# Attention value products and their output copies moved one step later in the TensorE and ScalarE step loops

A Trainium2 kernel in raw Bass, reviewed for correctness before it was run.

## The reference

~~~python
import math
import jax, jax.numpy as jnp
from jax import lax
import numpy as np
D_MODEL = 1024
BATCH = 1
SEQ = 512
DEPTH = 1
CHUNK = 64
Q_BLOCK = 128
EPS = 1e-6
NEG_INF = -1e30
MLA_HEADS = 8
MLA_Q_RANK = 384
MLA_KV_RANK = 256
MLA_NOPE_DIM = 64
MLA_ROPE_DIM = 32
MLA_V_DIM = 64
ROPE_BASE = 10000.0
SWA_Q_HEADS = 16
SWA_KV_HEADS = 2
SWA_GROUP = SWA_Q_HEADS // SWA_KV_HEADS
SWA_HEAD_DIM = 64
SWA_WINDOW = 128
SWA_WINDOW_CHUNKS = SWA_WINDOW // CHUNK
REL_BUCKETS = 32
REL_MAX_DIST = 128
D_FF = 2816
N_BRANCHES = 2
IN_SIZES = (MLA_Q_RANK, MLA_KV_RANK, MLA_ROPE_DIM,
            SWA_Q_HEADS * SWA_HEAD_DIM, SWA_KV_HEADS * SWA_HEAD_DIM, SWA_KV_HEADS * SWA_HEAD_DIM)
D_IN = sum(IN_SIZES)
IN_SPLIT_POINTS = tuple(int(s) for s in np.cumsum(IN_SIZES)[:-1])
MLA_OUT = MLA_HEADS * MLA_V_DIM
SWA_OUT = SWA_Q_HEADS * SWA_HEAD_DIM
kernel_name = "chunk_causal_hybrid_mla_swa_block"
def rms_norm(x, g):
    xf = x.astype(jnp.float32)
    y = xf * lax.rsqrt(jnp.mean(xf * xf, axis=-1, keepdims=True) + EPS)
    return (y * g.astype(jnp.float32)).astype(x.dtype)
def swiglu(x, w1, w3, w2):
    return (jax.nn.silu(x @ w1) * (x @ w3)) @ w2
def rope_tables(seq_len):
    inv_freq = ROPE_BASE ** (-jnp.arange(0, MLA_ROPE_DIM, 2, dtype=jnp.float32) / MLA_ROPE_DIM)
    ang = jnp.arange(seq_len, dtype=jnp.float32)[:, None] * inv_freq[None, :]
    return jnp.cos(ang), jnp.sin(ang)
def apply_rope(x, cos, sin):
    xf = x.astype(jnp.float32)
    x1, x2 = jnp.split(xf, 2, axis=-1)
    out = jnp.concatenate([x1 * cos - x2 * sin, x2 * cos + x1 * sin], axis=-1)
    return out.astype(x.dtype)
def t5_bucket(n):
    half = REL_BUCKETS // 2
    max_exact = half // 2
    ret = jnp.where(n < 0, half, 0)
    n = jnp.abs(n)
    large = max_exact + (jnp.log(jnp.maximum(n, 1).astype(jnp.float32) / max_exact)
                         / math.log(REL_MAX_DIST / max_exact) * (half - max_exact)).astype(jnp.int32)
    large = jnp.minimum(large, half - 1)
    return ret + jnp.where(n < max_exact, n, large)
def band_rel_bias(rel_table):
    qi = jnp.arange(CHUNK, dtype=jnp.int32)[:, None]
    kk = jnp.arange(SWA_WINDOW_CHUNKS * CHUNK, dtype=jnp.int32)[None, :]
    dist = qi + (SWA_WINDOW_CHUNKS - 1) * CHUNK - kk
    bias = rel_table[t5_bucket(dist)]
    return jnp.transpose(bias, (2, 0, 1)).astype(jnp.float32)
def mla_attention(c_q, c_kv, k_pe, cos, sin, q_norm, w_uq, kv_norm, w_ukv):
    B, S, _ = c_q.shape
    q = (rms_norm(c_q, q_norm) @ w_uq).reshape(B, S, MLA_HEADS, MLA_NOPE_DIM + MLA_ROPE_DIM)
    q_nope, q_pe = q[..., :MLA_NOPE_DIM], q[..., MLA_NOPE_DIM:]
    kv = (rms_norm(c_kv, kv_norm) @ w_ukv).reshape(B, S, MLA_HEADS, MLA_NOPE_DIM + MLA_V_DIM)
    k_nope, v = kv[..., :MLA_NOPE_DIM], kv[..., MLA_NOPE_DIM:]
    q_pe = apply_rope(q_pe, cos[:, None, :], sin[:, None, :])
    k_pe = apply_rope(k_pe, cos, sin)
    scale = (MLA_NOPE_DIM + MLA_ROPE_DIM) ** -0.5
    outs = []
    for i in range(S // Q_BLOCK):
        q0, q1 = i * Q_BLOCK, (i + 1) * Q_BLOCK
        logits = (jnp.einsum('bqhd,bkhd->bhqk', q_nope[:, q0:q1], k_nope[:, :q1])
                  + jnp.einsum('bqhr,bkr->bhqk', q_pe[:, q0:q1], k_pe[:, :q1]))
        logits = logits.astype(jnp.float32) * scale
        q_chunk = jnp.arange(q0, q1) // CHUNK
        k_chunk = jnp.arange(q1) // CHUNK
        mask = k_chunk[None, :] <= q_chunk[:, None]
        logits = jnp.where(mask[None, None], logits, NEG_INF)
        p = jax.nn.softmax(logits, axis=-1).astype(v.dtype)
        outs.append(jnp.einsum('bhqk,bkhd->bqhd', p, v[:, :q1]))
    return jnp.concatenate(outs, axis=1).reshape(B, S, MLA_OUT)
def swa_attention(q, k, v, rel_bias, sinks):
    B, S, _ = q.shape
    n_chunks = S // CHUNK
    W = SWA_WINDOW_CHUNKS
    q = q.reshape(B, n_chunks, CHUNK, SWA_KV_HEADS, SWA_GROUP, SWA_HEAD_DIM)
    def band(t):
        t = t.reshape(B, n_chunks, CHUNK, SWA_KV_HEADS, SWA_HEAD_DIM)
        tp = jnp.pad(t, ((0, 0), (W - 1, 0), (0, 0), (0, 0), (0, 0)))
        return jnp.concatenate([tp[:, j:j + n_chunks] for j in range(W)], axis=2)
    kb, vb = band(k), band(v)
    logits = jnp.einsum('bcqhgd,bckhd->bchgqk', q, kb).astype(jnp.float32) * (SWA_HEAD_DIM ** -0.5)
    logits = logits + rel_bias.reshape(SWA_KV_HEADS, SWA_GROUP, CHUNK, W * CHUNK)
    key_chunk = (jnp.arange(n_chunks)[:, None]
                 + (jnp.arange(W * CHUNK) // CHUNK)[None, :] - (W - 1))
    valid = key_chunk >= 0
    logits = jnp.where(valid[None, :, None, None, None, :], logits, NEG_INF)
    sink = sinks.astype(jnp.float32).reshape(SWA_KV_HEADS, SWA_GROUP)[None, None, :, :, None, None]
    m = jnp.maximum(jnp.max(logits, axis=-1, keepdims=True), sink)
    p = jnp.exp(logits - m)
    denom = jnp.sum(p, axis=-1, keepdims=True) + jnp.exp(sink - m)
    p = (p / denom).astype(vb.dtype)
    o = jnp.einsum('bchgqk,bckhd->bcqhgd', p, vb)
    return o.reshape(B, S, SWA_OUT)
def setup_inputs(seed: int = 0) -> dict:
    key = jax.random.key(seed)
    ks = jax.random.split(key, 24)
    def dense(k, fan_in, fan_out):
        return jax.random.normal(k, (DEPTH, fan_in, fan_out), jnp.float32) * fan_in ** -0.5
    def gain(k, dim):
        return 1.0 + 0.01 * jax.random.normal(k, (DEPTH, dim), jnp.float32)
    return {
        "x": jax.random.normal(ks[0], (BATCH, SEQ, D_MODEL), jnp.float32),
        "ffn1_norm": gain(ks[1], D_MODEL),
        "ffn1_w1": dense(ks[2], D_MODEL, D_FF),
        "ffn1_w3": dense(ks[3], D_MODEL, D_FF),
        "ffn1_w2": dense(ks[4], D_FF, D_MODEL),
        "mix_norm": gain(ks[5], D_MODEL),
        "w_in": dense(ks[6], D_MODEL, D_IN),
        "mla_q_norm": gain(ks[7], MLA_Q_RANK),
        "mla_w_uq": dense(ks[8], MLA_Q_RANK, MLA_HEADS * (MLA_NOPE_DIM + MLA_ROPE_DIM)),
        "mla_kv_norm": gain(ks[9], MLA_KV_RANK),
        "mla_w_ukv": dense(ks[10], MLA_KV_RANK, MLA_HEADS * (MLA_NOPE_DIM + MLA_V_DIM)),
        "rel_table": 0.5 * jax.random.normal(ks[11], (REL_BUCKETS, SWA_Q_HEADS), jnp.float32),
        "swa_sinks": 0.5 * jax.random.normal(ks[12], (DEPTH, SWA_Q_HEADS), jnp.float32),
        "w_gate": dense(ks[13], D_MODEL, N_BRANCHES * D_MODEL),
        "w_o_mla": dense(ks[14], MLA_OUT, D_MODEL),
        "w_o_swa": dense(ks[15], SWA_OUT, D_MODEL),
        "w_out": dense(ks[16], D_MODEL, D_MODEL),
        "ffn2_norm": gain(ks[17], D_MODEL),
        "ffn2_w1": dense(ks[18], D_MODEL, D_FF),
        "ffn2_w3": dense(ks[19], D_MODEL, D_FF),
        "ffn2_w2": dense(ks[20], D_FF, D_MODEL),
        "final_norm": 1.0 + 0.01 * jax.random.normal(ks[21], (D_MODEL,), jnp.float32),
    }
def reference(x, ffn1_norm, ffn1_w1, ffn1_w3, ffn1_w2, mix_norm, w_in, mla_q_norm, mla_w_uq,
              mla_kv_norm, mla_w_ukv, rel_table, swa_sinks, w_gate, w_o_mla, w_o_swa, w_out,
              ffn2_norm, ffn2_w1, ffn2_w3, ffn2_w2, final_norm):
    S = x.shape[1]
    rel_bias = band_rel_bias(rel_table)
    cos, sin = rope_tables(S)
    for l in range(DEPTH):
        x = x + 0.5 * swiglu(rms_norm(x, ffn1_norm[l]), ffn1_w1[l], ffn1_w3[l], ffn1_w2[l])
        h = rms_norm(x, mix_norm[l])
        proj = h @ w_in[l]
        c_q, c_kv, k_pe, q_s, k_s, v_s = jnp.split(proj, IN_SPLIT_POINTS, axis=-1)
        y_mla = mla_attention(c_q, c_kv, k_pe, cos, sin, mla_q_norm[l], mla_w_uq[l],
                              mla_kv_norm[l], mla_w_ukv[l]) @ w_o_mla[l]
        y_swa = swa_attention(q_s, k_s, v_s, rel_bias, swa_sinks[l]) @ w_o_swa[l]
        g_mla, g_swa = jnp.split(jax.nn.sigmoid(h @ w_gate[l]), N_BRANCHES, axis=-1)
        x = x + (g_mla * y_mla + g_swa * y_swa) @ w_out[l]
        x = x + 0.5 * swiglu(rms_norm(x, ffn2_norm[l]), ffn2_w1[l], ffn2_w3[l], ffn2_w2[l])
    return rms_norm(x, final_norm)
_drawn_inputs = setup_inputs
def setup_inputs(seed=0):
    import zlib
    import numpy as np
    out = dict(_drawn_inputs(seed))
    spreads = {}
    factors = {'ffn1_norm': 8.0,
     'mix_norm': 8.0,
     'mla_q_norm': 22.916,
     'mla_kv_norm': 25.453,
     'swa_sinks': 8.0,
     'ffn2_norm': 47.033,
     'final_norm': 30.078,
     'rel_table': 3.924}
    for name, (base, spread) in spreads.items():
        noise = np.random.default_rng([zlib.crc32(name.encode()), seed]).standard_normal(out[name].shape)
        drawn = base * np.exp(spread * noise) if base else spread * noise
        out[name] = __import__('jax').numpy.asarray(drawn.astype(out[name].dtype))
    for name, factor in factors.items():
        out[name] = (out[name] * factor).astype(out[name].dtype)
    return out
~~~

## The kernel before

This version passed the check below.

Parts that the change does not touch are left out, as marked.

~~~python
import concourse.bass as bass
from concourse import mybir
from contextlib import ExitStack
import numpy as np
D, S, FF = 1024, 512, 2816
P = 128
KD = D // P
EPS = 1e-6
CHUNK = 64
NC = S // CHUNK
TT = S // P
NEG = -1e30
QR, KVR, ROPE, NOPE, VD = 384, 256, 32, 64, 64
MH = 8
SH, SKV, SD = 16, 2, 64
SG = SH // SKV
BUCKETS, MAX_DIST = 32, 128
BAND = 2 * CHUNK
NDIST = BAND + CHUNK - 1
PARTS = (8, 8, 6)
UNIT = 8 * P
STAGED, SPLIT = 4, 2
U_KS, U_VS, U_QS, U_LAT, U_KPE, U_UK, U_UV, U_UQ, U_GATE, U_OA, U_OB, U_OUT, U_MIX = (
    0, 1, 2, 10, 15, 16, 17, 18, 21, 37, 41, 49, 57)
G_QS, G_LAT, G_SUM, G_SPREAD, G_KPE, G_UK, G_UV, G_UQ, G_GATE, G_OA, G_OB, G_OUT, G_MIX = (
    2, (10, 11, 12, 14, 16), {"kv": 13, "q": 18}, {"kv": 15, "q": 23}, 17, 19, 24, 28, 36, 52, 60, 68, 76)
FFN_UNITS = 2 * sum(PARTS) + KD * len(PARTS)
MIX_U = MIX_G = FFN_UNITS
FFN2_U, FFN2_G = MIX_U + U_MIX, MIX_G + G_MIX
UNITS = FFN2_U + FFN_UNITS
W_STEPS, M_STEPS = NC * 2, MH * TT
STEPS = W_STEPS + M_STEPS
def fillers():
# ... lines 34 to 45 left out
    plan = [pieces[:2]]
    for todo, steps in ((pieces[2:], W_STEPS - 3), (later, STEPS - W_STEPS + 3)):
        total, spent, at = sum(cost[p[0]] for p in todo), 0, 0
        for n in range(steps):
            plan.append([])
            while at < len(todo) and (spent + cost[todo[at][0]] / 2) * steps < total * (n + 1):
                spent += cost[todo[at][0]]
                plan[-1].append(todo[at])
# ... lines 54 to 77 left out
def trunk_layer(nc, x_t, gains, ffn1_w1, ffn1_w3, ffn1_w2, ffn2_w1, ffn2_w3, ffn2_w2, w_in, w_kpe, w_uk,
# ... lines 79 to 81 left out
    ALU, ACT, AX = mybir.AluOpType, mybir.ActivationFunctionType, mybir.AxisListType
    bias_rows = nc.dram_tensor("bias_rows", [SH, CHUNK, NDIST], f32)
    with ExitStack() as ctx:
        def sb(name, shape, dt=f32, scope=ctx):
            return scope.enter_context(nc.sbuf_tensor(name, shape, dt))
        def sem(name):
            return ctx.enter_context(nc.semaphore(name))
# ... lines 89 to 137 left out
        bank = [ctx.enter_context(nc.psum_tensor(f"bank{b}", [P, S], f32)) for b in range(8)]
        O_BANK, S_BANK, T_BANK, RMS_BANK, SUM_BANK = 2, 4, 6, 6, 7
# ... lines 140 to 168 left out
        NORM_TILES = (KD, KD, KVR // P, QR // P, KD, KD)
# ... lines 170 to 175 left out
        LATENT = {"kv": (NORM_KV, (0, 1)), "q": (NORM_Q, (2, 3, 4))}
        PLAN = fillers()
        POOL_OUT = (6, 7)
        M_SCALE = float(NOPE + ROPE) ** -0.5
        FFNS = ((0, 0, 0, ffn1_w1, ffn1_w3, ffn1_w2), (FFN2_U, FFN2_G, sum(PARTS), ffn2_w1, ffn2_w3, ffn2_w2))
# ... lines 181 to 197 left out
        def m_step(n):
            m = n - W_STEPS
            return m // (2 * TT) * 2 + m % 2, m // 2 % TT
        PAIR_END = {W_STEPS + 2 * TT * (pair + 1) - 1: pair for pair in range(MH // 2)}
        block = ctx.enter_context(nc.Block())
        @block.sync
        def _(sp):
# ... lines 205 to 208 left out
            def ffn_loads(ub, w1, w3, w2):
                f0 = 0
                for nf in PARTS:
                    def up(i):
                        for j in range(2):
                            load(w1[f0 + 2 * i + j], ub + 2 * j, i)
                            if isinstance(i, int) and ub + i == 0 and j == 0:
                                sp.dma_start(x[:, 0, :], x_t[:, 0, :]).then_inc(x_in[0], 16)
                                sp.dma_start(x[:, 1, :], x_t[:, 1, :]).then_inc(x_in[1], 16)
                            load(w3[f0 + 2 * i + j], ub + 2 * j + 1, i)
                            if isinstance(i, int) and ub + i == 0 and j == 0:
                                for k in range(2, KD):
                                    sp.dma_start(x[:, k, :], x_t[:, k, :]).then_inc(x_in[k], 16)
# ... lines 222 to 267 left out
        def _(pool):
# ... lines 269 to 286 left out
            def ffn_program(fb, n, of, bring=None):
                root(of)
                for p, nf in enumerate(PARTS):
# ... lines 290 to 296 left out
                    fb += nf
                    if p == 0 and bring:
                        bring()
                clear_acc(n)
# ... lines 301 to 329 left out
            def filler(kind, t, part):
                rope_rows = slice(NOPE, NOPE + ROPE)
                if kind == "latent" and part == 1:
                    n, first = (NORM_KV, 0) if t < 2 else (NORM_Q, 2)
                    alone(acc_done, sq_base[n] + t - first + 1)
                    add_square(n, t - first)
                elif kind == "sum":
                    alone(root_ready, LATENT[part][0] + 1)
                    root(LATENT[part][0])
                elif kind == "kpe" and part == 1:
                    alone(kpe_ready, 1)
                    pool.wait_ge(kpe_step, 2)
# ... lines 342 to 349 left out
            for piece in PLAN[0]:
                filler(*piece)
            for n in range(STEPS):
                if n + 1 < W_STEPS:
                    normalise(n + 1)
                for piece in PLAN[n + 1]:
# ... lines 356 to 372 left out
        def _(act):
# ... lines 374 to 378 left out
            def split_hi(u, i=0):
                if isinstance(i, int) and u + 4 * i >= UNITS:
                    return
                act.wait_ge(staged_in[u % STAGED], 16 * (u // STAGED + 1) + 16 * i)
# ... lines 383 to 448 left out
                if k >= 2:
                    square_free(NORM_X1, k - 2)
                    square(NORM_X1, x[:, k - 2, :], k - 2)
            for k in (KD - 2, KD - 1):
                square_free(NORM_X1, k)
                square(NORM_X1, x[:, k, :], k)
            ffn_program(0, 0, 0, NORM_MIX, 1)
            u, g = MIX_U, MIX_G
            def exponentials(n):
                b = bank[S_BANK + n % 2]
                act.wait_ge(max_ready, n + 1)
                if n >= 2:
                    act.wait_ge(t_ready, n - 1)
                if n < W_STEPS:
                    nc.scalar.activation(sinkd[:, n % 2, :], sinkd[:, n % 2, :], ACT.Exp)
                    for t in range(4):
                        e = nc.scalar.activation(probs[:, n % 2, t * P:(t + 1) * P], b[:, t * P:(t + 1) * P], ACT.Exp,
                                                 bias=nmax[:, n % 2, t:t + 1], accum_out=den[:, n % 2, t:t + 1])
                    e.then_inc(exp_done, 1)
                else:
                    keys = query_keys(m_step(n)[1])
                    nc.scalar.activation(probs[:, n % 2, 0:keys], b[:, 0:keys], ACT.Exp, bias=nmax[:, n % 2, 0:1],
                                         scale=M_SCALE, accum_out=den[:, n % 2, 0:1]).then_inc(exp_done, 1)
            def read_transposed(n):
                cols = S if n < W_STEPS else query_keys(m_step(n)[1])
                act.wait_ge(t_ready, n + 1)
                if n >= 2:
                    act.wait_ge(pv_done, n - 1)
                nc.scalar.activation(probs_t[:, n % 2, 0:cols], bank[T_BANK + n % 2][:, 0:cols], ACT.Copy)\
                    .then_inc(t_read, 1)
            def read_output(n):
                if n < W_STEPS:
                    c, half = n // 2, n % 2
                    act.wait_ge(pv_done, n + 1)
                    nc.scalar.activation(qs[:, 2 * half:2 * half + 2, c, :, :],
                                         bank[O_BANK][:, half * 2 * P:(half + 1) * 2 * P]
                                         .rearrange("p (a b c) -> p a b c", a=2, b=2),
                                         ACT.Copy).then_inc(o_read, 1)
                elif n in PAIR_END:
                    pair = PAIR_END[n]
                    act.wait_ge(pv_done, n + 1)
                    nc.scalar.activation(qm[:, 2 * pair, :], bank[O_BANK][:, :], ACT.Copy)\
                        .then_inc(o_read, 1)
            def om_hi(pairs):
                for pair in pairs:
                    act.wait_ge(s_ready, STEPS)
                    act.wait_ge(o_read, W_STEPS + pair + 1)
                    nc.scalar.activation(om[:, 0, pair, :], qm[:, 2 * pair, :], ACT.Copy).then_inc(om_hi_done, 1)
            def filler(kind, t, part):
                if kind == "latent" and part == 1:
                    split_hi(u + U_LAT + t + SPLIT)
                    n, first = (NORM_KV, 0) if t < 2 else (NORM_Q, 2)
                    act.wait_ge(grp_read, g + G_LAT[t] + 1)
                    square_free(n, t - first)
                    square(n, lat[:, t, :], t - first)
                elif kind == "round":
                    act.wait_ge(grp_read, g + G_SPREAD[part] + 1)
                    for k in LATENT[part][1]:
                        nc.scalar.activation(lat_hi[:, k, :], lat[:, k, :], ACT.Copy).then_inc(lat_hi_done, 1)
                elif kind == "kpe" and part == 1:
                    split_hi(u + U_KPE + SPLIT)
                elif kind == "uk":
                    act.wait_ge(grp_read, g + G_UK + t)
                    act.wait_ge(grp_ready, g + G_UK + t + 1)
                    b = filler_bank(G_UK + t)
                    nc.scalar.activation(km[0:NOPE, 2 * t, :], b[0:NOPE, :], ACT.Copy)
                    nc.scalar.activation(km[0:NOPE, 2 * t + 1, :], b[NOPE:2 * NOPE, :], ACT.Copy).then_inc(grp_read, 1)
                    if t == 3:
                        split_hi(u + U_UK + SPLIT)
                elif kind == "uv":
                    act.wait_ge(grp_read, g + G_UV + t)
                    act.wait_ge(grp_ready, g + G_UV + t + 1)
                    nc.scalar.activation(vm[:, t, :], filler_bank(G_UV + t)[:, :], ACT.Copy).then_inc(grp_read, 1)
                    if t == 3:
                        split_hi(u + U_UV + SPLIT)
                elif kind == "uq":
                    act.wait_ge(grp_ready, g + G_UQ + t + 1)
                    nc.scalar.activation(qm[0:NOPE, t, :], filler_bank(G_UQ + t)[0:NOPE, :], ACT.Copy)\
                        .then_inc(q_nope, 1)
                    for w in range(U_UQ, U_GATE):
                        if groups_by(u + w) == g + G_UQ + t + 1:
                            split_hi(u + w + SPLIT)
                elif kind == "gate" and part == 1:
                    split_hi(u + U_GATE + t + SPLIT)
                    act.wait_ge(grp_read, g + G_GATE + t + 1)
                    nc.scalar.activation(gates[:, t // 2, t % 2, :], gates[:, t // 2, t % 2, :], ACT.Tanh,
                                         scale=0.5).then_inc(gate_tanh, 1)
            for w in range(U_LAT):
                if w == U_LAT - 1:
                    exponentials(0)
                split_hi(u + w + SPLIT)
                if w == 4:
                    act.wait_ge(vband_banked, 1)
                    for half in range(2):
                        nc.scalar.activation(vband[:, 4 * half:4 * half + 4, :].rearrange("p a b -> p (a b)"),
                                             bank[S_BANK + half][:, :], ACT.Copy).then_inc(vband_ready, 1)
            exponentials(1)
            for piece in PLAN[0]:
                filler(*piece)
            for n in range(STEPS):
                if n >= 1:
                    read_output(n - 1)
                read_transposed(n)
                if n + 2 < STEPS:
                    exponentials(n + 2)
                for piece in PLAN[n + 1]:
                    filler(*piece)
            om_hi(range(3))
            read_output(STEPS - 1)
            om_hi((3,))
            filler("gate", 2 * KD - 1, 1)
            def swa_hi(k):
                act.wait_ge(grp_ready, g + G_OA)
                nc.scalar.activation(xg_hi[:, k, :].rearrange("p (c q) -> p c q", c=NC), qs[:, k // 2, :, k % 2, :],
                                     ACT.Copy).then_inc(swa_hi_done, 1)
            for d in range(KD):
                swa_hi(d)
                if d % 2 == 1:
                    split_hi(u + U_OA + d // 2 + SPLIT)
            def ob_tiles(i):
                for j in range(4):
                    split_hi(u + U_OB + j + SPLIT, i)
                    act.wait_ge(sum_made, j + 1 + 4 * i)
                    nc.scalar.activation(summed[:, 4 * i + j, 0, :], gsum[:, j % 2, :], ACT.Copy)\
                        .then_inc(sum_hi_done, 1)
            loop(act, 2, ob_tiles)
            loop(act, 2, lambda i: down_tiles(u + U_OUT, g + G_OUT, NORM_X2, 2, i))
            ffn_program(FFN2_U, FFN2_G, sum(PARTS), NORM_OUT, None)
            act.wait_ge(rms_banked, spread_at[NORM_OUT])
            nc.scalar.activation(rms[:, :], bank[RMS_BANK][:, :], ACT.Copy).then_inc(rms_ready, 1)
        @block.vector
        def _(dve):
            def split_lo(u, i=0):
                if isinstance(i, int) and u + 4 * i >= UNITS:
                    return
                dve.wait_ge(hi_done, u + 1 + 4 * i)
                nc.vector.tensor_tensor(w_lo[:, u % SPLIT, :], staged[:, u % STAGED, :],
                                        w_hi[:, u % SPLIT, :].bitcast(f32), ALU.subtract).then_inc(lo_done, 1)
            def scale_lo(layer, t, i=0):
                k = 4 * i + t
                dve.wait_ge(xg_hi_done, KD * layer + t + 1 + 4 * i)
                nc.vector.scalar_tensor_tensor(out=xg_lo[:, k, :], in0=x[:, k, :],
                                               scalar=gain[:, layer * KD + k, :],
                                               in1=xg_hi[:, k, :].bitcast(f32), op0=ALU.mult, op1=ALU.subtract)\
                    .then_inc(xg_ready, 1)
            def variance(n, b, signal):
                dve.wait_ge(*summed_at[n])
                nc.vector.tensor_scalar(var[:, :], b[:, 0:TT], 1.0 / norm_width[n], EPS, ALU.mult, ALU.add)\
                    .then_inc(signal, 1)
            def rstd_columns(n):
                step = 3 * n
                def done(ins):
                    nonlocal step
                    ins.then_inc(rstd_step, 1)
                    step += 1
                    dve.wait_ge(rstd_step, step)
                dve.wait_ge(root_ready, n + 1)
                if n == 0:
                    dve.wait_ge(table_in, 1)
                done(nc.vector.tensor_tensor(corr[:, :], rstd[:, :], rstd[:, :], ALU.mult))
                done(nc.vector.scalar_tensor_tensor(out=corr[:, :], in0=corr[:, :], scalar=-0.5, in1=var[:, :],
                                                    op0=ALU.mult, op1=ALU.mult))
                done(nc.vector.scalar_tensor_tensor(out=rstd[:, :], in0=corr[:, :], scalar=1.5, in1=rstd[:, :],
                                                    op0=ALU.add, op1=ALU.mult))
                nc.vector.tensor_tensor(diag[:, :, :], idn[:, :].unsqueeze(1).to_broadcast([P, TT, P]),
                                        rstd[:, :].unsqueeze(2).to_broadcast([P, TT, P]), ALU.mult)\
                    .then_inc(diag_ready, 1)
            def read_rms(n):
                dve.wait_ge(rms_banked, spread_at[n])
                nc.vector.tensor_copy(rms[:, :], bank[RMS_BANK][:, :]).then_inc(rms_ready, 1)
                dve.wait_ge(rms_ready, spread_at[n])
            def read_a(g, j, i):
                dve.wait_ge(grp_ready, g + 1 + 4 * i)
                nc.vector.tensor_tensor(a_rms[:, j, :], bank[g % 4][:, :], rms[:, :], ALU.mult).then_inc(grp_read, 1)
            def finish_silu(f, j, i):
                dve.wait_ge(tanh_done, f + 1 + 2 * i)
                nc.vector.scalar_tensor_tensor(out=silu[:, j, :], in0=silu[:, j, :], scalar=1.0, in1=a_rms[:, j, :],
                                               op0=ALU.add, op1=ALU.mult).then_inc(silu_step, 1)
                dve.wait_ge(silu_step, 2 * f + 1 + 4 * i)
                nc.vector.tensor_tensor(silu[:, j, :], silu[:, j, :], rms[:, :], ALU.mult).then_inc(silu_step, 1)
            def read_b(g, f, j, i):
                dve.wait_ge(grp_ready, g + 1 + 4 * i)
                dve.wait_ge(silu_step, 2 * f + 2 + 4 * i)
                wait_past(dve, h_ready, f - 1 + 2 * i)
                nc.vector.tensor_tensor(hid[:, j, :], bank[g % 4][:, :], silu[:, j, :], ALU.mult).then_inc(grp_read, 1)
            def up_tile(u, g, f, j, i):
                read_a(g, j, i)
                split_lo(u + SPLIT, i)
                finish_silu(f, j, i)
                read_b(g + 1, f, j, i)
                split_lo(u + 1 + SPLIT, i)
            def down_tiles(u, g, factor, layer, i):
                for j in range(4):
                    k = 4 * i + j
                    dve.wait_ge(grp_ready, g + j + 1 + 4 * i)
                    nc.vector.scalar_tensor_tensor(out=x[:, k, :], in0=bank[(g + j) % 4][:, :], scalar=factor,
                                                   in1=x[:, k, :], op0=ALU.mult, op1=ALU.add).then_inc(grp_read, 1)
                    split_lo(u + j + SPLIT, i)
                    if layer is not None:
                        scale_lo(layer, j, i)
            def ffn_program(u, g, fb, layer, n, bring=None):
                for p, nf in enumerate(PARTS):
# ... lines 651 to 689 left out
            def scores(n):
# ... lines 691 to 696 left out
                if n >= 2:
                    dve.wait_ge(exp_done, n - 1)
                if n < W_STEPS:
                    c, half = n // 2, n % 2
                    tiles = b[:, :].rearrange("p (t k) -> p t k", t=4)
# ... lines 702 to 718 left out
            def normalise(n):
# ... lines 720 to 723 left out
                dve.wait_ge(exp_done, n + 1)
                if n < W_STEPS:
                    if n >= 2:
                        dve.wait_ge(swa_probs, n - 1)
                    done(nc.vector.tensor_tensor(den[:, n % 2, :], den[:, n % 2, :], sinkd[:, n % 2, :], ALU.add))
                    nc.vector.reciprocal(rden[:, n % 2, :], den[:, n % 2, :]).then_inc(swa_rden, 1)
                else:
                    keys = query_keys(m_step(n)[1])
                    if n < W_STEPS + 2:
                        dve.wait_ge(swa_probs, n - 1)
                    done(nc.vector.reciprocal(rden[:, n % 2, 0:1], den[:, n % 2, 0:1]))
# ... lines 735 to 741 left out
            def filler(kind, t, part):
                if kind == "latent" and part == 1:
                    gg = g + G_LAT[t]
                    dve.wait_ge(grp_ready, gg + 1)
# ... lines 746 to 764 left out
                elif kind == "rest":
                    for k in LATENT[part][1]:
                        dve.wait_ge(lat_hi_done, k + 1)
                        nc.vector.tensor_tensor(lat_lo[:, k, :], lat[:, k, :], lat_hi[:, k, :].bitcast(f32),
                                                ALU.subtract).then_inc(lat_ready, 1)
                elif kind == "kpe" and part == 1:
                    gg = g + G_KPE
                    dve.wait_ge(grp_ready, gg + 1)
# ... lines 773 to 780 left out
                elif kind == "uk":
# ... lines 782 to 784 left out
                    for h in range(max(2 * t, 1), 2 * t + 2):
                        nc.vector.tensor_copy(km[NOPE:NOPE + ROPE, h, :], km[NOPE:NOPE + ROPE, 0, :])\
                            .then_inc(kpe_ready, 1)
                elif kind == "uv" and t == 3:
                    split_lo(u + U_UV + SPLIT)
                elif kind == "uq":
# ... lines 791 to 803 left out
                    for w in range(U_UQ, U_GATE):
                        if groups_by(u + w) == gg + 1:
                            split_lo(u + w + SPLIT)
                elif kind == "gate" and part == 1:
                    gg = g + G_GATE + t
                    dve.wait_ge(grp_ready, gg + 1)
# ... lines 810 to 845 left out
            for piece in PLAN[0]:
                filler(*piece)
            for n in range(STEPS):
                if n + 1 < STEPS:
                    normalise(n + 1)
                if n + 2 < STEPS:
                    scores(n + 2)
                for piece in PLAN[n + 1]:
# ... lines 854 to 895 left out
        def _(pe):
# ... lines 897 to 914 left out
            def pair_product(u, g, src, nk, i=0, arrive=None):
                for half in range(2):
                    for j in range(2):
# ... lines 918 to 920 left out
                        for k in range(half * nk // 2, (half + 1) * nk // 2):
                            if arrive and j == 0:
                                pe.wait_ge(arrive[0], arrive[1] + k + 1)
                            last = three(bank[(g + j) % 4][:, :], slice(k * P, (k + 1) * P), u + j, *src(k),
# ... lines 925 to 973 left out
            def scores(n):
# ... lines 975 to 978 left out
                else:
                    pe.wait_ge(exp_done, n - 1)
                if n < W_STEPS:
                    c, half = n // 2, n % 2
                    for j in range(2):
# ... lines 984 to 1009 left out
                if w == U_LAT - 2:
                    scores(0)
            def transposes(n):
                b = bank[T_BANK + n % 2]
                if n < W_STEPS:
                    pe.wait_ge(swa_probs, n + 1)
                else:
                    pe.wait_ge(mla_probs, n - W_STEPS + 1)
                if n >= 2:
                    pe.wait_ge(t_read, n - 1)
                for t in range(4 if n < W_STEPS else m_step(n)[1] + 1):
                    to = (t % 2) * 2 + t // 2 if n < W_STEPS else t
                    last = nc.tensor.transpose(b[:, to * P:(to + 1) * P], probs[:, n % 2, t * P:(t + 1) * P], idn[:, :])
                last.then_inc(t_ready, 1)
            def swa_values(n):
                half = n % 2
                pe.wait_ge(t_read, n + 1)
                if n >= 2:
                    pe.wait_ge(o_read, n - 1)
                for h in range(SKV):
                    rows = slice(h * SD, (h + 1) * SD)
                    last = nc.tensor.matmul(bank[O_BANK][rows, half * 2 * P:(half + 1) * 2 * P], vband[:, n // 2, rows],
                                            probs_t[:, n % 2, h * 2 * P:(h + 1) * 2 * P], start=True, stop=True)
                last.then_inc(pv_done, 1)
            def mla_values(n):
                h, i = m_step(n)
                pe.wait_ge(t_read, n + 2)
                if i == 0:
                    pe.wait_ge(o_read, W_STEPS + h // 2)
                    pe.wait_ge(grp_read, g + G_UV + TT)
                for t in range(i + 1):
                    for head in (h, h + 1):
                        rows = slice((head - h) * VD, (head - h + 1) * VD)
                        e = nc.tensor.matmul(bank[O_BANK][rows, norm_rows(i)],
                                             vm[:, t, head * VD:(head + 1) * VD],
                                             probs_t[:, (n + head - h) % 2, norm_rows(t)],
                                             start=t == 0, stop=t == i)
                        if t == i:
                            e.then_inc(pv_done, 1)
            def latent(t):
                return lat_hi[:, t, :], lat_lo[:, t, :]
            def next_bank(r):
                pe.wait_ge(grp_read, g + r - 2)
                return filler_bank(r)
            def half_product(uu, r, half, width=P):
                if half == 0:
                    unit_ready(uu)
                    next_bank(r)
                for k in range(4 * half, 4 * half + 4):
                    last = three(filler_bank(r)[0:width, :], slice(k * width, (k + 1) * width), uu, *from_x(k),
                                 k == 0, k == KD - 1)
                if half == 1:
                    last.then_inc(grp_ready, 1)
            def filler(kind, t, part):
                if kind == "latent":
                    half_product(u + U_LAT + t, G_LAT[t], part)
                elif kind == "kpe":
                    half_product(u + U_KPE, G_KPE, part, 2 * ROPE)
                elif kind == "gate":
                    half_product(u + U_GATE + t, G_GATE + t, part)
                elif kind == "sum":
                    sum_squares(LATENT[part][0], next_bank(G_SUM[part]), grp_ready)
                elif kind == "spread":
                    spread_rms(LATENT[part][0], next_bank(G_SPREAD[part]), grp_ready)
                elif kind == "uk":
                    unit_ready(u + U_UK)
                    o = next_bank(G_UK + t)[:, :]
                    pe.wait_ge(lat_ready, 2)
                    for k in range(2):
                        last = three(o, slice((2 * t + k) * P, (2 * t + k + 1) * P), u + U_UK, *latent(k),
                                     k == 0, k == 1)
                    last.then_inc(grp_ready, 1)
                elif kind == "uv":
                    unit_ready(u + U_UV)
                    slot = (u + U_UV) % SPLIT
                    o = next_bank(G_UV + t)[:, :]
                    for k in range(2):
                        vh, vl = (w[:, slot, k * S:(k + 1) * S] for w in (w_hi, w_lo))
                        ch, cl = (v[:, k, norm_rows(t)] for v in (lat_hi, lat_lo))
                        nc.tensor.matmul(o, ch, vh, start=k == 0, stop=False)
                        nc.tensor.matmul(o, ch, vl, start=False, stop=False)
                        last = nc.tensor.matmul(o, cl, vh, start=False, stop=k == 1)
                    last.then_inc(grp_ready, 1)
                elif kind == "uq":
                    o = next_bank(G_UQ + t)[:, :]
                    pe.wait_ge(lat_ready, 5)
                    for k in range(3):
                        tile = 3 * t + k
                        unit_ready(u + U_UQ + tile // 8)
                        last = three(o, slice((tile % 8) * P, (tile % 8 + 1) * P), u + U_UQ + tile // 8,
                                     *latent(2 + k), k == 0, k == 2)
                    last.then_inc(grp_ready, 1)
            filler(*PLAN[0][0])
            scores(1)
            for piece in PLAN[0][1:]:
                filler(*piece)
            for n in range(STEPS):
                if n + 2 < STEPS:
                    scores(n + 2)
                transposes(n)
                for piece in PLAN[n + 1]:
                    filler(*piece)
                if n < W_STEPS:
                    swa_values(n)
                elif n % 2 == 1:
                    mla_values(n - 1)
            filler("gate", 2 * KD - 1, 0)
            filler("gate", 2 * KD - 1, 1)
            pe.wait_ge(om_ready, MH // 2)
            for d in range(KD):
                uu, gg = u + U_OA + d // 2, g + G_OA + d
                unit_ready(uu)
                if d < 2:
                    pe.wait_ge(grp_read, gg - 1)
                o = bank_free(gg)[:, :]
                for k in range(4):
                    tile = d % 2 * 4 + k
                    last = three(o, slice(tile * P, (tile + 1) * P), uu, om[:, 0, k, :], om[:, 1, k, :], k == 0, k == 3)
                last.then_inc(grp_ready, 1)
            pe.wait_ge(swa_ready, KD)
            def ob_tiles(i):
                for j in range(4):
                    product(u + U_OB + j, g + G_OB + j, from_x, KD, i)
            def from_sum(k):
                return summed[:, k, 0, :], summed[:, k, 1, :]
            def out_tiles(i):
                pair_product(u + U_OUT, g + G_OUT, from_sum, KD, i, arrive=(sum_ready, 0))
                for j in (2, 3):
                    product(u + U_OUT + j, g + G_OUT + j, from_sum, KD, i)
            loop(pe, 2, ob_tiles)
            loop(pe, 2, out_tiles)
            ffn_program(FFN2_U, FFN2_G, sum(PARTS), 2, NORM_X2)
            sum_squares(NORM_OUT)
            pe.wait_ge(sq_done, sq_base[NORM_OUT + 1])
            for t in range(TT):
                last = nc.tensor.matmul(bank[RMS_BANK][:, t:t + 1], sq[:, (sq_base[NORM_OUT + 1] - 1) % 2, norm_rows(t)],
                                        one[:, 0:1], start=True, stop=True)
            last.then_inc(ss_ready, 1)
            spread_rms(NORM_OUT)
def buckets():
    half = BUCKETS // 2
    exact = half // 2
    n = BAND - 1 - np.arange(NDIST)
    a = np.abs(n)
    large = exact + (np.log(np.maximum(a, 1).astype(np.float32) / np.float32(exact))
                     / np.float32(np.log(MAX_DIST / exact)) * np.float32(half - exact)).astype(np.int32)
    return np.where(n < 0, half, 0) + np.where(a < exact, a, np.minimum(large, half - 1))
def constants():
    onehot = (np.arange(BUCKETS)[:, None] == buckets()[None, :]).astype(np.float32)
    inv = np.float32(10000.0) ** (-np.arange(0, ROPE, 2, dtype=np.float32) / np.float32(ROPE))
    ang = inv[:, None] * np.arange(S, dtype=np.float32)[None, :]
    cos, sin = np.cos(ang), np.sin(ang)
    rope = np.concatenate([cos, cos, -sin, sin] * 2).astype(np.float32)
    mask = np.zeros((P, P), np.float32)
    mask[:CHUNK, CHUNK:] = NEG
    return dict(ident=np.eye(P, dtype=np.float32), ones=np.ones((P, P), np.float32), onehot=onehot, rope=rope, mask=mask)
def lay_out(a):
    def tiles(w):
        k, m = w.shape
        return w.reshape(k // P, P, m // P, P).transpose(2, 1, 0, 3).reshape(m // P, P, k)
    def columns(v):
        return v.reshape(-1, P).T
    w_in, w_uq, w_ukv = a["w_in"][0], a["mla_w_uq"][0], a["mla_w_ukv"][0]
    kv0 = QR + KVR
    swap = np.concatenate([np.arange(ROPE // 2, ROPE), np.arange(ROPE // 2)])
    q0 = kv0 + ROPE
    k0 = q0 + SH * SD
    heads = np.arange(SH).reshape(SKV, SG).T.reshape(-1)
    q_cols = w_in[:, q0:k0].reshape(D, SH, SD)[:, heads].reshape(D, SH * SD)
    big = np.concatenate([w_in[:, QR:kv0], w_in[:, 0:QR], w_in[:, k0:], q_cols], axis=1)
    kpe = w_in[:, kv0:q0]
    kpe = np.concatenate([kpe, kpe[:, swap]], axis=1)
    uq = w_uq.reshape(QR, MH, NOPE + ROPE)
    uq = np.concatenate([uq, uq[:, :, NOPE + swap]], axis=2)
    uq = uq.reshape(3, P, MH, P).transpose(2, 0, 1, 3).reshape(3, 8, P, P).transpose(0, 2, 1, 3)
    ukv = w_ukv.reshape(KVR, MH, NOPE + VD)
    uk = tiles(ukv[:, :, :NOPE].reshape(KVR, MH * NOPE))
    uv = ukv[:, :, NOPE:].reshape(2, P, MH * VD).transpose(1, 0, 2)
    gate = tiles(a["w_gate"][0]).reshape(2, KD, P, D).transpose(1, 0, 2, 3)
    oa = tiles(a["w_o_mla"][0]).reshape(4, 2, P, 4 * P).transpose(0, 2, 1, 3)
    ob = a["w_o_swa"][0].reshape(SH, SD, D)[heads].reshape(SH * SD, D)
    gains = np.concatenate([columns(a[k].reshape(-1)) for k in
                            ("ffn1_norm", "mix_norm", "ffn2_norm", "final_norm", "mla_kv_norm", "mla_q_norm")], axis=1)
    head = np.arange(SH).reshape(SKV, 2, 2, 2).transpose(3, 1, 2, 0).reshape(2, 2, 4)
    sinks = np.repeat(a["swa_sinks"][0][head], CHUNK, axis=0)
    out = dict(x_t=a["x"][0].T.reshape(KD, P, S).transpose(1, 0, 2), gains=gains)
    for n in (1, 2):
        for w in ("w1", "w3", "w2"):
            out[f"ffn{n}_{w}"] = tiles(a[f"ffn{n}_{w}"][0])
    out.update(w_in=tiles(big), w_kpe=kpe.reshape(KD, P, 2 * ROPE).transpose(1, 0, 2).reshape(P, -1),
               w_uk=uk.transpose(1, 0, 2).reshape(P, -1), w_uv=uv.reshape(P, -1), w_uq=uq.reshape(3, P, UNIT),
               w_gate=gate.reshape(16, P, D), w_oa=oa.reshape(4, P, UNIT), w_ob=tiles(ob), w_out=tiles(a["w_out"][0]),
               rel_table=a["rel_table"], sinks=sinks)
    out.update(constants())
    return out
def kernel(**inputs):
    import concourse.bacc as bacc
    from concourse.bass_utils import run_bass_kernel_spmd
    nc = bacc.Bacc("TRN2", target_bir_lowering=False, num_devices=1)
    arrays, args = {}, {}
    for name, a in lay_out({k: np.asarray(v) for k, v in inputs.items()}).items():
        a = np.ascontiguousarray(a)
        arrays[f"in_{name}"] = a
        args[name] = nc.dram_tensor(f"in_{name}", a.shape, mybir.dt.from_np(a.dtype), kind="ExternalInput").ap()
    args["out"] = nc.dram_tensor("out", (P, KD, S), mybir.dt.float32, kind="ExternalOutput").ap()
    trunk_layer(nc, **args)
    r = run_bass_kernel_spmd(nc, [arrays], core_ids=[0])
    y = r.results[0]["out"]
    return np.ascontiguousarray(y.transpose(1, 0, 2).reshape(D, S).T)[None]
~~~

## The change

The change deepens the software pipeline of the 48 attention steps. TensorE now issues the value product of an earlier step right after the transposes of the current one, so it no longer stands waiting for ScalarE to copy the transposed probabilities it has just produced. ScalarE's `read_output` moves back by one step to match. The last MLA value product is drained after the loop, behind the first half of the last gate product.

~~~diff
--- before.py
+++ after.py
@@ -545,10 +545,10 @@
             exponentials(1)
             for piece in PLAN[0]:
                 filler(*piece)
             for n in range(STEPS):
-                if n >= 1:
-                    read_output(n - 1)
+                if n >= 2:
+                    read_output(n - 2)
                 read_transposed(n)
                 if n + 2 < STEPS:
                     exponentials(n + 2)
                 for piece in PLAN[n + 1]:
@@ -1106,15 +1106,16 @@
             for n in range(STEPS):
                 if n + 2 < STEPS:
                     scores(n + 2)
                 transposes(n)
+                if 1 <= n <= W_STEPS:
+                    swa_values(n - 1)
+                elif n > W_STEPS and n % 2 == 0:
+                    mla_values(n - 2)
                 for piece in PLAN[n + 1]:
                     filler(*piece)
-                if n < W_STEPS:
-                    swa_values(n)
-                elif n % 2 == 1:
-                    mla_values(n - 1)
             filler("gate", 2 * KD - 1, 0)
+            mla_values(STEPS - 2)
             filler("gate", 2 * KD - 1, 1)
             pe.wait_ge(om_ready, MH // 2)
             for d in range(KD):
                 uu, gg = u + U_OA + d // 2, g + G_OA + d
~~~

## The check

The check is the build for the chip, then a run in the instruction-level simulator with its race detector on. The run must end, and the outputs must be finite and agree with the reference within bounds. The ways it can end:

A. it passes
B. a data race: two accesses to the same memory (SBUF, PSUM or DRAM) that nothing orders, a PSUM bank conflict among them
C. a semaphore race: a wait that different increments can meet, or an increment or clear that is not ordered with a wait and can change what the wait sees
D. deadlock or hang: instructions wait on each other for ever, whether the build finds the cycle, the simulator stops, or the run times out
E. NaN or inf turns up in an output or on the way
F. wrong values: finite, but they differ from the reference by more than the check allows
G. a read of memory that was never written or still holds another tile's data, or an access out of bounds
H. the build refuses the kernel: no space, an operand or instruction that the hardware rules do not allow, or a check of the builder such as low-precision accumulation
I. the chip stops the program with an error

## The review, before the run

Constants: W_STEPS = 16, STEPS = 48, PAIR_END = {23, 31, 39, 47}.

**Coverage.** TensorE issues `swa_values(0..15)` at n = 1..16. It issues `mla_values(16, 18, …, 44)` at n = 18..46, and `mla_values(46)` after the loop. ScalarE calls `read_output(0..45)` in the loop and `read_output(47)` after it. The skipped call, 46, is neither below 16 nor in PAIR_END, so it did nothing. Totals stay at pv_done = 16 + 32 = 48 and o_read = 16 + 4 = 20. Safe.

**Deadlock.** ScalarE step n needs pv_done ≥ n-1.
- In the SWA part that comes from `swa_values(n-2)`, in TensorE step n-1.
- For even MLA n from 18 on it comes from `mla_values(n-2)`, in TensorE step n, after `transposes(n)` and before the fillers.
- `mla_values(n-2)` waits for t_read ≥ n, which ScalarE step n-1 supplies.
- At a pair change, `mla_values(24)` (TensorE step 26) waits for o_read ≥ 17. `read_output(23)` gives that in ScalarE step 25, after `mla_values(22)` in TensorE step 24.
- At the tail, gate 15's first half needs only weights and earlier groups, and then `mla_values(46)` releases `read_output(47)`.

No cycle is visible.

**probs_t.** `read_transposed(n)` still waits for pv_done ≥ n-1 before it overwrites a slot. For n = 18 the count 17 comes from the first head's last matmul, and that head is the slot's user. Safe.

**T banks and probs.** The waits on t_read ≥ n-1 and t_ready ≥ n-1 are unchanged. Safe.

**qm and om.** `read_output(23)` overwrites `qm[:, 0, :]` only after pv_done ≥ 24, later than every score of that pair. `om_hi` keeps its s_ready and o_read waits. The later reuse of bank 2 sits behind `pe.wait_ge(om_ready, MH // 2)`. Safe as far as the visible lines show.

**O_BANK, bank 2.** This place deserves the least trust. SWA steps alternate between columns 0:256 and 256:512 of a single 2 KiB bank. `swa_values(n)` carries two relevant waits: `pe.wait_ge(t_read, n + 1)` and, from n = 2, `pe.wait_ge(o_read, n - 1)`. The second covers only `read_output(n-2)`, the earlier user of the same half.

Before the change, ScalarE ran `read_output(n-1)` and then `read_transposed(n)`. The wait on t_read ≥ n+1 therefore also proved that the other half had been read. TensorE and ScalarE never met in bank 2.

After the change, ScalarE step n runs `read_output(n-2)` and then `read_transposed(n)`. `read_output(n-1)` has moved behind that signal, into step n+1.

Take n = 1. `swa_values(1)` runs in TensorE step 2 and waits for t_read ≥ 2, from ScalarE step 1. It has no o_read wait. `read_output(0)` opens ScalarE step 2 and waits only for pv_done ≥ 1. The other paths into TensorE step 2 do not help:
- `scores(4)` waits for exp_done ≥ 3, from ScalarE step 0.
- `transposes(2)` waits for t_read ≥ 1 and for swa_probs ≥ 3, which rests on the same exp_done.
- The fillers issued in step 1 can depend at most on ScalarE's earlier fillers.

Nothing orders the two in either direction, and the pattern repeats up to `swa_values(15)` against `read_output(14)`.

The columns are disjoint, but the bank is the same. The two heads write rows 0:64 and 64:128, and the copy reads all 128 partitions, so every quadrant is shared. The Trainium skill's PSUM page says a TensorE write overlapping a ScalarE read in one bank and quadrant is a collision even at disjoint columns, and asks for guarding by bank. A detector working on banks reports this. One working on bytes would let it through, because the half-level waits are correct.

**MLA part of bank 2.** Only TensorE touches the bank within a pair, and the next pair waits for o_read. Safe.

**Numerics, shapes, dtypes, uninitialised reads.** The same instructions run on the same operands, and each read still follows its producer. Accumulation groups of fillers and value products stay in separate banks.

Chances: A 20%, B 72%, C 2%, D 3%, E 0%, F 1%, G 1%, H 0%, I 1%.
Forecast: B.

## The result

The version failed with a data race.

~~~text
PsumBankConflict: PSUM bank conflict (core 0): Activation READ(bank2) and the earlier PE WRITE(bank2) both use PSUM bank 2, partitions 0-31, and nothing orders them: the earlier instruction is PE instruction #1928 and engine Activation is only synchronized with PE instructions through #1909. Two engines may not access one 2048-byte PSUM bank within the same 32-partition quadrant at the same time, reads included and whether or not their bytes overlap (here partitions 0-63 on PE and 0-127 on Activation): the bank is one single-ported RAM per partition and the hardware does not arbitrate. On trn2 the NEFF runs to completion and NRT reports TRAINIUM_NC_ERROR_TYPE_PSUM_COLLISION (NRT_EXEC_COMPLETED_WITH_ERR, code 1004), a colliding read can return corrupted data and a colliding Activation or DVE write is mostly dropped; measured for every pairing of a PE write, an Activation read or write and a DVE read or write in one block, clean across quadrants and across banks. Order the two with a semaphore wait, or put them on different banks. (neuron-cc's scheduler fences such pairs, in a pass concourse does not run; Tile serializes the accesses to each PSUM bank.)
Prior Instruction I-6302 :  PE Matmult wait:S[t_read]>=2 out=[dt.float32@bank2_set+256:[[512, 64], [1, 256]]] in=[dt.float32@probs_t_set+512:[[1024, 128], [1, 256]], dt.float32@vband_set:[[1024, 128], [1, 64]]] start_tensor_calc=True stop_tensor_calc=True tile_size=(128, 64) tile_position=(0, 0) 
Current Instruction I-1909 : ACT Activation wait:S[pv_done]>=1 out=[dt.float32@qs_set:[[4096, 128], [1024, 2], [1, 128]]] in=[dt.float32@bank2_set:[[512, 128], [1, 256]], 0, 1, 0] func=ActivationFunctionType.Copy  update:S[o_read]++1
~~~

## The repair

A later version passed the same check. Against the failing version:

~~~diff
--- before.py
+++ after.py
@@ -540,21 +540,21 @@
                 if w == 4:
                     act.wait_ge(vband_banked, 1)
                     for half in range(2):
                         nc.scalar.activation(vband[:, 4 * half:4 * half + 4, :].rearrange("p a b -> p (a b)"),
                                              bank[S_BANK + half][:, :], ACT.Copy).then_inc(vband_ready, 1)
             exponentials(1)
             for piece in PLAN[0]:
                 filler(*piece)
             for n in range(STEPS):
-                if n >= 2:
-                    read_output(n - 2)
                 read_transposed(n)
+                if n >= 1:
+                    read_output(n - 1)
                 if n + 2 < STEPS:
                     exponentials(n + 2)
                 for piece in PLAN[n + 1]:
                     filler(*piece)
             om_hi(range(3))
             read_output(STEPS - 1)
             om_hi((3,))
             filler("gate", 2 * KD - 1, 1)
             def swa_hi(k):
@@ -1018,20 +1018,20 @@
                 if n >= 2:
                     pe.wait_ge(t_read, n - 1)
                 for t in range(4 if n < W_STEPS else m_step(n)[1] + 1):
                     to = (t % 2) * 2 + t // 2 if n < W_STEPS else t
                     last = nc.tensor.transpose(b[:, to * P:(to + 1) * P], probs[:, n % 2, t * P:(t + 1) * P], idn[:, :])
                 last.then_inc(t_ready, 1)
             def swa_values(n):
                 half = n % 2
                 pe.wait_ge(t_read, n + 1)
-                if n >= 2:
-                    pe.wait_ge(o_read, n - 1)
+                if n >= 1:
+                    pe.wait_ge(o_read, n)
                 for h in range(SKV):
                     rows = slice(h * SD, (h + 1) * SD)
                     last = nc.tensor.matmul(bank[O_BANK][rows, half * 2 * P:(half + 1) * 2 * P], vband[:, n // 2, rows],
                                             probs_t[:, n % 2, h * 2 * P:(h + 1) * 2 * P], start=True, stop=True)
                 last.then_inc(pv_done, 1)
             def mla_values(n):
                 h, i = m_step(n)
                 pe.wait_ge(t_read, n + 2)
                 if i == 0:
~~~

## Which parts matter

Each of these was run through the same check:

- only the part of the repair at lines 549 to 552 (from `if n >= 2:`) of the failing version: failed with a data race ("PsumBankConflict: PSUM bank conflict (core 0): PE WRITE(bank2) and the earlier Activation READ(bank2) both use PSUM bank 2, partitions 0-31, and nothing orders them: the earlier instruction is Activation instruction #182 and engine PE is only synchronized with Activation instructions through #181. Two engines may not access one 2048-byte PSUM bank within the same 32-partition quadrant at the same time, reads included and whether or not their bytes overlap (here partitions 0-127 on Activation and 0-63 on PE): the bank is one single-ported RAM per partitio")
- only the part of the repair at lines 1027 to 1028 (from `if n >= 2:`) of the failing version: passed the check

## Why

**The fault.** All SWA value products share `bank[O_BANK]`, bank 2. Even steps use columns 0:256 and odd steps use 256:512. `swa_values` carries two waits: `pe.wait_ge(t_read, n + 1)`, and `pe.wait_ge(o_read, n - 1)` from n = 2 on. The second reaches no further than `read_output(n - 2)`, the last reader of the same half.

Nothing explicit guarded the other half. ScalarE's code order did it: in step n, `read_output(n - 1)` stood before `read_transposed(n)`, which increments `t_read`. A count of n + 1 therefore also proved that the other half had been copied out.

The change makes ScalarE step n run `read_output(n - 2)` and then `read_transposed(n)`. `read_output(n - 1)` moves to the start of step n + 1, behind the signal that TensorE waits for. The o_read wait was not raised to replace the lost guarantee.

**How the message arises.** The write it prints waits for `S[t_read]>=2` and goes to `bank2_set+256`. That is `swa_values(1)`: n + 1 = 2, half = 1, and no o_read wait because n is below 2. Its output is on partitions 0-63, the first head. The read waits for `S[pv_done]>=1`, takes the first 256 columns and increments `o_read`. That is `read_output(0)`.

In TensorE's code `swa_values(1)` stands in step 2, and its t_read count comes from ScalarE step 1. `read_output(0)` opens ScalarE step 2, and its own wait asks only for `swa_values(0)`, from TensorE step 1. Once those are done, either may go first. The columns are disjoint, but the bank and the quadrants of partitions 0-63 are shared.

**The repair.** Its two parts were run separately.
- The TensorE part alone passed. It replaces the wait by `pe.wait_ge(o_read, n)` from n = 1. `swa_values(n)` now waits for `read_output(n - 1)`, which itself waited for pv_done ≥ n from `swa_values(n - 1)`. SWA writes and reads of bank 2 strictly alternate. The semaphore orders the two engines, so this cures the conflict and does not merely silence the check.
- The ScalarE part alone failed with a conflict in the same bank, now with the read first. It restores `read_output(n - 1)` to step n but places it after `read_transposed(n)`, so t_read still does not cover it. The message fits: the read is Activation instruction #182, and PE is synchronized only through #181. Taking #181 as `read_transposed(1)` and #182 as `read_output(0)` is inferred from the code order, because that message prints no operands.

The ScalarE reorder is therefore not needed for this check. The new wait closes no cycle with the failing version's ScalarE order either. `read_output(n - 1)` in ScalarE step n + 1 needs `swa_values(n - 1)`, which TensorE issues in step n, before `swa_values(n)` in step n + 1.

**What is not settled.** The message names one conflict. That the later pairs up to `swa_values(15)` against `read_output(14)` were unordered too follows from the printed waits only. No run shows whether any output value would have been wrong, or what the ScalarE reorder does to the time. Moving `read_output(n - 1)` back before `read_transposed(n)` while keeping the TensorE delay would restore the old proof through t_read, but it was not run.

## On a chip

Yes, if the two accesses overlap in time: the Trainium skill's PSUM page reports that a TensorE write and a ScalarE read in one bank and quadrant raise a collision error (status 1004) even at disjoint columns, and that the read mostly returns wrong data, here the attention output copied to `qs`. Whether they would overlap in this kernel's timing on a chip is not shown.

## The review in hindsight

The forecast was right, down to the pair. The deciding step was asking what `t_read` still proved once `read_output(n-1)` had "moved behind that signal, into step n+1". The review then tested n = 1, where `swa_values` has no o_read wait, and closed the other paths into TensorE step 2 through `scores(4)` and `transposes(2)`. The tool's operands, `t_read>=2` against `pv_done>=1`, are the two instructions it named.

One real flaw is the hedge "One working on bytes would let it through", which appears to carry much of the 20% on A. The description of the check counts a PSUM bank conflict among the data races, so that doubt could have been closed by reading it.

## What to carry to other kernels

When a change delays an instruction past a semaphore increment on its own engine, list everything that increment used to prove by code order, not only the data it is named for. For PSUM, check ordering by bank and 32-partition quadrant: double-buffering by column halves of one bank does not let one engine write while another reads in the same quadrants. If the implicit proof is lost, check that an explicit wait covers the other engine's newest access of that bank and quadrant, as the raised wait in the one-part run here did, and that the wait closes no cycle. Moving the read to an earlier step while it still stands behind the signal did not by itself remove the conflict.
